# A change to a kernel

A Trainium2 kernel in Tile for eight cores. Each change is traced through the code before it is run; then its result is given, and at the end why.

## The reference

~~~python
import jax, jax.numpy as jnp
from jax import lax
import numpy as np
D_MODEL = 1024
BATCH = 1
SEQ = 1024
DEPTH = 1
N_META = 16
HEAD_DIM = 64
ATTN_HEADS = (D_MODEL // 2) // HEAD_DIM
KV_HEADS = 2
GQA_GROUP = ATTN_HEADS // KV_HEADS
ATTN_WIDTH = ATTN_HEADS * HEAD_DIM
KV_WIDTH = KV_HEADS * HEAD_DIM
LRU_WIDTH = D_MODEL // 2
LRU_BLOCKS = 8
LRU_BLOCK = LRU_WIDTH // LRU_BLOCKS
LRU_C = 8.0
CONV_WIDTH = 4
WINDOW = 128
BLOCK = 128
PAD = BLOCK - N_META
MIX_WIDTH = ATTN_WIDTH + LRU_WIDTH
IN_WIDTH = ATTN_WIDTH + 2 * KV_WIDTH + 2 * LRU_WIDTH
D_FF = 4 * D_MODEL
EPS = 1e-6
NEG = -1e30
kernel_name = "hymba_griffin_swa_sink_hybrid"
def rmsnorm(x, g):
    xf = x.astype(jnp.float32)
    y = xf * lax.rsqrt(jnp.mean(xf * xf, axis=-1, keepdims=True) + EPS)
    return (y * g.astype(jnp.float32)).astype(x.dtype)
def causal_depthwise_conv(x, w, b):
    c = x.shape[-1]
    y = lax.conv_general_dilated(
        x, w[:, None, :].astype(x.dtype), window_strides=(1,),
        padding=[(CONV_WIDTH - 1, 0)],
        dimension_numbers=("NWC", "WIO", "NWC"), feature_group_count=c)
    return y + b.astype(x.dtype)
def rg_lru(x, w_a, b_a, w_x, b_x, lam):
    bsz, t, _ = x.shape
    xb = x.reshape(bsz, t, LRU_BLOCKS, LRU_BLOCK)
    gate_r = jnp.einsum("btnc,ncd->btnd", xb, w_a).reshape(bsz, t, LRU_WIDTH) + b_a
    gate_i = jnp.einsum("btnc,ncd->btnd", xb, w_x).reshape(bsz, t, LRU_WIDTH) + b_x
    r = jax.nn.sigmoid(gate_r.astype(jnp.float32))
    i = jax.nn.sigmoid(gate_i.astype(jnp.float32))
    log_a = -LRU_C * r * jax.nn.softplus(-lam.astype(jnp.float32))
    a = jnp.exp(log_a)
    mult = jnp.sqrt(-jnp.expm1(2.0 * log_a))
    u = mult * (i * x.astype(jnp.float32))
    def combine(left, right):
        a_l, b_l = left
        a_r, b_r = right
        return a_l * a_r, a_r * b_l + b_r
    _, h = lax.associative_scan(combine, (a, u), axis=1)
    return h
def sliding_window_attention_with_sinks(q, k, v, sinks):
    bsz, t, _, _ = q.shape
    pad_cfg = ((0, 0), (PAD, 0), (0, 0), (0, 0))
    qp, kp, vp = jnp.pad(q, pad_cfg), jnp.pad(k, pad_cfg), jnp.pad(v, pad_cfg)
    tp = t + PAD
    nb = tp // BLOCK
    qb = qp.reshape(bsz, nb, BLOCK, KV_HEADS, GQA_GROUP, HEAD_DIM)
    kb = kp.reshape(bsz, nb, BLOCK, KV_HEADS, HEAD_DIM)
    vb = vp.reshape(bsz, nb, BLOCK, KV_HEADS, HEAD_DIM)
    blk_pad = ((0, 0), (1, 0), (0, 0), (0, 0), (0, 0))
    kk = jnp.concatenate([jnp.pad(kb, blk_pad)[:, :-1], kb], axis=2)
    vv = jnp.concatenate([jnp.pad(vb, blk_pad)[:, :-1], vb], axis=2)
    scale = HEAD_DIM ** -0.5
    s = jnp.einsum("bnqkgd,bnskd->bnkgqs", qb, kk,
                   preferred_element_type=jnp.float32) * scale
    blk = jnp.arange(nb)[:, None] * BLOCK
    qpos = blk + jnp.arange(BLOCK)[None, :]
    kpos = blk - BLOCK + jnp.arange(2 * BLOCK)[None, :]
    diff = qpos[:, :, None] - kpos[:, None, :]
    valid = (diff >= 0) & (diff < WINDOW) & (kpos[:, None, :] >= PAD)
    s = jnp.where(valid[None, :, None, None], s, NEG)
    sink = sinks.astype(jnp.float32).reshape(1, 1, KV_HEADS, GQA_GROUP, 1, 1)
    m = jnp.maximum(jnp.max(s, axis=-1, keepdims=True), sink)
    p = jnp.exp(s - m)
    denom = jnp.sum(p, axis=-1, keepdims=True) + jnp.exp(sink - m)
    o = jnp.einsum("bnkgqs,bnskd->bnqkgd", (p / denom).astype(v.dtype), vv)
    return o.reshape(bsz, tp, ATTN_WIDTH)[:, PAD:]
def setup_float32(seed: int = 0) -> dict:
    key = jax.random.key(0)
    ks = jax.random.split(key, 20)
    f32 = jnp.float32
    def nrm(k, shape, scale):
        return jax.random.normal(k, shape, f32) * scale
    u = jax.random.uniform(ks[10], (DEPTH, LRU_WIDTH), f32, 0.9, 0.999)
    a0 = u ** (1.0 / LRU_C)
    lru_lambda = jnp.log(a0) - jnp.log1p(-a0)
    return {
        "x": nrm(ks[0], (BATCH, SEQ, D_MODEL), 1.0),
        "meta_tokens": nrm(ks[1], (N_META, D_MODEL), 1.0),
        "g_pre_mix": 1.0 + nrm(ks[2], (DEPTH, D_MODEL), 0.05),
        "w_in": nrm(ks[3], (DEPTH, D_MODEL, IN_WIDTH), D_MODEL ** -0.5),
        "conv_w": nrm(ks[4], (DEPTH, CONV_WIDTH, LRU_WIDTH), CONV_WIDTH ** -0.5),
        "conv_b": nrm(ks[5], (DEPTH, LRU_WIDTH), 0.01),
        "w_a": nrm(ks[6], (DEPTH, LRU_BLOCKS, LRU_BLOCK, LRU_BLOCK), LRU_BLOCK ** -0.5),
        "b_a": nrm(ks[7], (DEPTH, LRU_WIDTH), 0.01),
        "w_x": nrm(ks[8], (DEPTH, LRU_BLOCKS, LRU_BLOCK, LRU_BLOCK), LRU_BLOCK ** -0.5),
        "b_x": nrm(ks[9], (DEPTH, LRU_WIDTH), 0.01),
        "lru_lambda": lru_lambda,
        "attn_sinks": nrm(ks[11], (DEPTH, ATTN_HEADS), 0.5),
        "w_out": nrm(ks[12], (DEPTH, MIX_WIDTH, D_MODEL), MIX_WIDTH ** -0.5),
        "g_post_mix": 1.0 + nrm(ks[13], (DEPTH, D_MODEL), 0.05),
        "g_pre_ffn": 1.0 + nrm(ks[14], (DEPTH, D_MODEL), 0.05),
        "w_ff1": nrm(ks[15], (DEPTH, D_MODEL, D_FF), D_MODEL ** -0.5),
        "w_ff2": nrm(ks[16], (DEPTH, D_FF, D_MODEL), D_FF ** -0.5),
        "g_post_ffn": 1.0 + nrm(ks[17], (DEPTH, D_MODEL), 0.05),
    }
def reference_float32(x, meta_tokens, g_pre_mix, w_in, conv_w, conv_b, w_a, b_a, w_x, b_x,
              lru_lambda, attn_sinks, w_out, g_post_mix, g_pre_ffn, w_ff1, w_ff2,
              g_post_ffn):
    bsz = x.shape[0]
    meta = jnp.broadcast_to(meta_tokens[None].astype(x.dtype), (bsz, N_META, D_MODEL))
    h = jnp.concatenate([meta, x], axis=1)
    t = h.shape[1]
    split_at = [ATTN_WIDTH, ATTN_WIDTH + KV_WIDTH, ATTN_WIDTH + 2 * KV_WIDTH,
                ATTN_WIDTH + 2 * KV_WIDTH + LRU_WIDTH]
    for l in range(DEPTH):
        u = rmsnorm(h, g_pre_mix[l])
        z = u @ w_in[l]
        q, k, v, xr, yr = jnp.split(z, split_at, axis=-1)
        attn = sliding_window_attention_with_sinks(
            q.reshape(bsz, t, ATTN_HEADS, HEAD_DIM),
            k.reshape(bsz, t, KV_HEADS, HEAD_DIM),
            v.reshape(bsz, t, KV_HEADS, HEAD_DIM),
            attn_sinks[l])
        xr = causal_depthwise_conv(xr, conv_w[l], conv_b[l])
        hr = rg_lru(xr, w_a[l], b_a[l], w_x[l], b_x[l], lru_lambda[l])
        rec = (jax.nn.gelu(yr.astype(jnp.float32)) * hr).astype(h.dtype)
        mix = jnp.concatenate([attn.astype(h.dtype), rec], axis=-1) @ w_out[l]
        h = h + rmsnorm(mix, g_post_mix[l])
        u = rmsnorm(h, g_pre_ffn[l])
        f = jnp.square(jax.nn.relu(u @ w_ff1[l])) @ w_ff2[l]
        h = h + rmsnorm(f, g_post_ffn[l])
    return h[:, N_META:]
_drawn_inputs = setup_float32
def setup_float32(seed=0):
    import zlib
    import numpy as np
    out = dict(_drawn_inputs(seed))
    spreads = {}
    factors = {'b_a': 33.567, 'b_x': 25.66, 'attn_sinks': 8.0}
    for name, (base, spread) in spreads.items():
        noise = np.random.default_rng([zlib.crc32(name.encode()), seed]).standard_normal(out[name].shape)
        drawn = base * np.exp(spread * noise) if base else spread * noise
        out[name] = __import__('jax').numpy.asarray(drawn.astype(out[name].dtype))
    for name, factor in factors.items():
        out[name] = (out[name] * factor).astype(out[name].dtype)
    return out
def setup_inputs():
    return {k: jnp.asarray(v).astype(jnp.bfloat16) for k, v in setup_float32(0).items()}
def reference(**inputs):
    out = reference_float32(**{k: v.astype(jnp.float32) for k, v in inputs.items()})
    return jax.tree.map(lambda v: v.astype(jnp.bfloat16), out)
~~~

## The kernel

This version passes the check below. Parts that the changes do not touch are left out, as marked.

~~~python
import concourse.bass as bass
import concourse.tile as tile
from concourse import mybir
from concourse.libnrt import (
    CoreAddress,
    get_dma_mask_from_physical,
    logical_to_physical_core_id,
)
from concourse.masks import make_identity
BF = mybir.dt.bfloat16
F32 = mybir.dt.float32
ACT = mybir.ActivationFunctionType
OP = mybir.AluOpType
AX = mybir.AxisListType
# ... lines 15 to 19 left out
N_ARMS = 512
# ... lines 21 to 27 stand in the diff
        "conv_w": (None, None, "hbm"),
        "conv_b": (None, "hbm"),
        "w_a": (None, "hbm", None, None),
        "b_a": (None, "hbm"),
# ... lines 32 to 38 left out
def _route(arm, r):
# ... lines 40 to 53 left out
def kernel(tc, ins, outs):
# ... lines 55 to 59 left out
    ):
        _body(tc, nc, ins, outs, const, work, psum)
def _body(tc, nc, ins, outs, const, work, psum):
    out = outs[0][0]
    x_in = ins["x"][0]
# ... lines 65 to 77 stand in the diff
    w_yr = const.tile([128, 8, 256], BF, name="w_yr")
    w_q = const.tile([128, 8, 256], BF, name="w_q")
    w_k = const.tile([128, 8, 128], BF, name="w_k")
# ... lines 81 to 85 left out
    before = const.tile([128, 8], F32, name="before")
# ... lines 87 to 91 left out
    vec = const.tile([20, 128], BF, name="vec")
# ... lines 93 to 111 stand in the diff
    w2 = ins["w_ff2"][0].rearrange("(k p) d -> p k d", p=128)
    nc.vector.memset(xh[0][0:112, :], 0.0)
    with tc.manual_schedule(engines={SP}):
        for arm in tc.SwitchCoreId([SP], n=N_ARMS):
            r = arm.logical % 8
            g, p = r // 2, r % 2
            for w in range(2):
# ... lines 119 to 124 left out
                if w == 0:
                    for dst, src in (
                        (vec[0:8, :], ins["g_pre_mix"][0].rearrange("(k p) -> k p", p=128)),
                        (vec[8:10, :], ins["lru_lambda"][0].rearrange("(t p) -> t p", p=128)),
                        (vec[10:18, :], ins["conv_w"][0].rearrange("w (t p) -> (w t) p", p=128)),
                        (vec[18:20, :], ins["conv_b"][0].rearrange("(t p) -> t p", p=128)),
                        (wa[:], ins["w_a"][0].rearrange("(t i) c d -> (i c) t d", i=2)),
                        (wx[:], ins["w_x"][0].rearrange("(t i) c d -> (i c) t d", i=2)),
# ... lines 133 to 142 stand in the diff
                    out=wo[:, 2 * half : 2 * half + 2, :],
                    in_=w_out[lo : lo + 256, :].rearrange("(k p) d -> p k d", p=128),
                )
        nc.sync.dma_start(out=gom[:], in_=ins["g_post_mix"][0:1, :].to_broadcast([128, 1024]))
# ... lines 147 to 150 left out
        for d in range(2):
            for c in range(0, 16, 2):
                cols = slice(d * 512, d * 512 + 512)
                pieces.append((ff2[c // 4][:, c % 4 : c % 4 + 2, cols], w2[:, c : c + 2, cols]))
        sent = []
        for dst, src in pieces:
            one = nc.sync.dma_start(out=dst, in_=src)
            if len(sent) >= DEPTH:
                tc.add_manual_dep(
                    one.ins, sent[-DEPTH].ins.name,
                    mybir.DependencyInfo(mybir.DependencyClass.Sync, mybir.DependencyReason.DATA),
                    reason="short queue",
# ... lines 163 to 177 stand in the diff
    gpmf, cbf = vf[:, 0:8], vf[:, 18:20]
    gpff = const.tile([128, 8], F32, name="gpff")
    c4 = const.tile([128, 2], F32, name="c4")
    diag = const.tile([128, 2, 4, 128], BF, name="diag")
    sinkf = const.tile([128, 4], F32, name="sinkf")
    nsink = const.tile([128, 4], F32, name="nsink")
    nmask = const.tile([128, 8], F32, name="nmask")
    nmates = const.tile([128, 8], F32, name="nmates")
    def stt(out, in0, scalar, in1, op0, op1):
        nc.vector.scalar_tensor_tensor(out=out, in0=in0, scalar=scalar, in1=in1, op0=op0, op1=op1)
    def ts(out, in0, s1, s2, op0, op1=None):
        kw = {} if op1 is None else dict(op1=op1)
        nc.vector.tensor_scalar(out=out, in0=in0, scalar1=s1, scalar2=s2, op0=op0, **kw)
    def tt(out, in0, in1, op):
        nc.vector.tensor_tensor(out=out, in0=in0, in1=in1, op=op)
    def mm(out, lhs, rhs, first, last):
        nc.tensor.matmul(out, lhs, rhs, start=first, stop=last)
# ... lines 195 to 198 left out
        for _ in range(14):
# ... lines 200 to 211 left out
        for dst, src in ((wab, wa), (wxb, wx)):
# ... lines 213 to 229 left out
        for arm in tc.SwitchCoreId([POOL], n=N_ARMS):
# ... lines 231 to 244 left out
    def ffn_params():
        vt2 = ps("vt2", 0, (128, 8), BF)
        nc.tensor.transpose(vt2[:], vec2[:], ident[0:8, 0:8])
        nc.vector.tensor_copy(gpff[:], vt2[:])
    def sumsq(eng, src, dst):
        n = src.shape[1]
        if eng is nc.scalar:
            nc.scalar.activation(j1[:, 0:n], src, ACT.Square, accum_out=dst)
        else:
            nc.vector.tensor_tensor_reduce(
                out=j2[:, 0:n], in0=src, in1=src, scale=1.0, scalar=0.0,
                op0=OP.mult, op1=OP.add, accum_out=dst,
            )
    def rstd32(a, b, name):
# ... lines 259 to 262 left out
        else:
            ts(e[:], a, b, 1024 * EPS, OP.add, OP.add)
        r = work.tile([128, n], F32, name=f"r_{name}", tag=f"r{n}", bufs=4)
        nc.gpsimd.tensor_tensor(out=r[:], in0=e[:], in1=mhalf[:, 0:n], op=OP.pow)
# ... lines 267 to 273 stand in the diff
        for i, k in enumerate(ks):
            nc.tensor.transpose(p[:, i, :], src[:, k * 128 : k * 128 + 128], ident[:])
        return p
    def scale_dve(dst, p, gain):
        n = p.shape[1]
        tt(dst, p, gain[:, 0:n].unsqueeze(2).to_broadcast([128, n, 128]), OP.mult)
    def scale_act(dst, p, gain):
        for i in range(p.shape[1]):
            nc.scalar.activation(dst[:, i, :], p[:, i, :], ACT.Copy, scale=gain[:, i : i + 1])
# ... lines 283 to 332 stand in the diff
                self.w, self.n = w, f"w{w}"
                n = self.n
                self.uta = work.tile([128, 5, 256], BF, name=f"uta_{n}", tag="uta")
                self.utb = work.tile([128, 3, 256], BF, name=f"utb_{n}", tag="utb")
            def u(self, k, lo, hi):
# ... lines 338 to 362 stand in the diff
                for t in range(2):
                    for k in range(8):
                        mm(zv[:, t, :], w_xr[:, k, t * 128 : t * 128 + 128], self.u(k, 109, 256), k == 0, k == 7)
                self.xr = self.f("xr", [128, 2, 147], BF, 2)
                nc.scalar.copy(self.xr[:], zv)
            def conv(self):
                zc = ps(f"zc_{self.n}", self.w)
                zv = zc[:, 0:288].rearrange("p (t c) -> p t c", t=2)
# ... lines 371 to 376 stand in the diff
            def gates(self):
                th = []
                for what, wb, bias in (("r", wab, ba), ("i", wxb, bx)):
                    zg = ps(f"zg{what}_{self.n}", self.w)
# ... lines 381 to 387 stand in the diff
                self.thr, self.thi = th
            def decay(self):
# ... lines 390 to 397 stand in the diff
                nc.scalar.activation(self.a[:], self.ylog[:], ACT.Exp)
            def decay2(self):
                self.a1 = self.f("a1", [128, 2, 144])
                stt(self.a1[:], self.a[:], 1.0, self.ic[:], OP.add, OP.mult)
                self.cum = self.f("cum", [128, 2, 144])
                for t in range(2):
                    nc.vector.tensor_tensor_scan(
# ... lines 405 to 414 stand in the diff
                self.hl = self.f("hl", [128, 2, 144])
                for t in range(2):
                    nc.vector.tensor_tensor_scan(
                        self.hl[:, t, :], self.a[:, t, :], u[:, t, :], 0.0, op0=OP.mult, op1=OP.add
# ... lines 419 to 422 left out
            def exchange(self):
                w = self.w
                inc = cc.remote_dma_broadcast_einops(
                    ag[w][:], self.ex[:].rearrange("p t e -> p (t e)"), remote_sem=s_ag[w],
                    repeat="R p f -> S p R f",
                )
                cc.wait_inc(s_ag[w], inc, acquire=[ag[w][:]])
            def fold(self, keep, skip, init, name):
# ... lines 431 to 439 left out
                for t in range(2):
                    nc.vector.tensor_tensor_scan(
                        st[:, t, :], am[:, :, t], hm[:, :, t],
                        0.0 if init is None else init[:, t, 7:8], op0=OP.mult, op1=OP.add,
# ... lines 444 to 460 stand in the diff
                self.gy = self.f("gy", [128, 2, 128])
                stt(self.gy[:].rearrange("p t c -> p (t c)"), self.yin[:], 1.0, self.zy_, OP.add, OP.mult)
            def gated(self):
                self.g1 = self.f("g1", [128, 2, 128])
# ... lines 465 to 494 stand in the diff
                for i in range(2):
                    s = ps(f"s{i}_{self.n}", self.w)
                    rows = slice(i * 64, i * 64 + 64)
                    for j in range(2):
                        o = s[:, j * 256 : j * 256 + 256]
# ... lines 500 to 523 stand in the diff
                tt(self.den[:], self.den[:], self.es[:], OP.add)
                rd = self.f("rd", [128, 4], bufs=2)
                nc.vector.reciprocal(out=rd[:], in_=self.den[:])
# ... lines 527 to 555 left out
            def states(self):
                h0 = self.fold(before, nmask, carry[0], f"in_{self.n}")
                self.rec = self.f("rec", [128, 2, 128], BF, 2)
                for t in range(2):
                    stt(self.rec[:, t, :], self.g2[:, t, :], h0[:, t, 7:8], self.g1[:, t, :], OP.mult, OP.add)
            def carry_on(self):
# ... lines 562 to 586 stand in the diff
                rr = rstd32(ssh[:], None, "f" + self.n)
                self.rr = rr
            def hstats2(self):
                self.r2 = const.tile([128, 1], F32, name=f"r2_{self.n}")
                ts(self.r2[:], self.rr[:], self.rr[:], 1024.0, OP.mult, OP.mult)
        class Ffn:
            def __init__(self, m):
                self.m, self.w, self.n = m, m.w, m.n
# ... lines 595 to 609 stand in the diff
                if cs[0] == 0:
                    self.z[i] = acc(f"z2{i}_{self.n}", hi - lo)
# ... lines 612 to 784 stand in the diff
~~~

## The check

Each version is built for the chip and then run in the instruction-level simulator with its race detector on. The run must end, and the outputs must be finite and agree with the reference within bounds. A version can fail by a data race, a semaphore race, a deadlock, NaN or inf, wrong values, a read of memory that it has not written, or a refusal by the build. The simulator fills memory that was never written with NaN and refuses most reads of bytes that still belong to an earlier tile. Tile gives a tile its slot at its first write; tiles of one tag take their slots in the order in which the code first writes them, while other ready work may be reordered; a deadlock over slots is found when the kernel is built. The race detector takes semaphore waits and drains, with what follows from them, as order. Queue order serves between TensorE's matmuls and transposes, except in the row-tile case below; on another engine it does not order a compute instruction's write after an earlier compute instruction's read, whatever the distance. It also counts as data races, when nothing orders them, two engines on one PSUM bank and 32-partition quadrant, reads included; two matmuls from different row tiles of one tiling mode into one bank and quadrant; and two Pool instructions in which different Q7 cores both read or both write the same 16 partitions, the cores being counted from each operand's start partition. A wait on an engine's compute instruction covers its earlier compute instructions. Most reads of SBUF or PSUM bytes last written under another tensor's name are refused, padding included.

## Change 1, to the kernel above

~~~diff
--- before.py
+++ after.py
@@ -21,7 +21,6 @@
 GROUP = [list(range(8))]
 NEG = -1e30
 EPS = 1e-6
-LN_QUARTER = -1.3862943611198906
 DEPTH = 4
 def input_shard_spec():
     return {
@@ -65,13 +64,15 @@
     w_in = ins["w_in"][0].rearrange("(k p) c -> p k c", p=128)
     w_out = ins["w_out"][0]
     def ps(name, w, shape=(128, 512), dtype=F32):
-        return psum.tile(list(shape), dtype, name=name, tag=f"g{w}", bufs=3 - w)
+        return psum.tile(list(shape), dtype, name=name, tag=f"g{w}", bufs=3)
     def acc(name, n=512, dtype=F32):
-        return psum.tile([128, n], dtype, name=name, tag="acc", bufs=3)
+        return psum.tile([128, n], dtype, name=name, tag="acc", bufs=2)
     ag = [const.tile([128, 8, 4], F32, name=f"ag{w}") for w in range(2)]
     mrx = [[const.tile([128, 512], BF, name=f"mrx{w}{d}") for d in range(2)] for w in range(2)]
-    frx = [[const.tile([128, 512], BF, name=f"frx{w}{d}") for d in range(2)] for w in range(2)]
-    orx = [const.tile([128, 3, 1024], BF, name=f"orx{w}") for w in range(2)]
+    frx = [
+        [const.tile([128, n], BF, name=f"frx{w}{d}") for d, n in enumerate((512, 256, 256))] for w in range(2)
+    ]
+    orx = [[const.tile([128, 3, 512], BF, name=f"orx{w}{d}") for d in range(2)] for w in range(2)]
     xo = [const.tile([128, 1024], BF, name=f"xo{w}") for w in range(2)]
     xh = [const.tile([128, 1024], BF, name=f"xh{w}") for w in range(2)]
     w_xr = const.tile([128, 8, 256], BF, name="w_xr")
@@ -93,19 +94,21 @@
     vec2 = const.tile([8, 128], BF, name="vec2")
     wa = const.tile([128, 2, 64], BF, name="wa")
     wx = const.tile([128, 2, 64], BF, name="wx")
-    ba = const.tile([1, 256], BF, name="ba")
-    bx = const.tile([1, 256], BF, name="bx")
+    ba = const.tile([128, 256], BF, name="ba")
+    bx = const.tile([128, 256], BF, name="bx")
     sink = const.tile([128, 4], BF, name="sink")
     wab = const.tile([128, 2, 128], BF, name="wab")
     wxb = const.tile([128, 2, 128], BF, name="wxb")
     gom = const.tile([128, 1024], BF, name="gom")
     gof = const.tile([128, 1024], BF, name="gof")
+    nc.vector.memset(ba[:], 0.0)
+    nc.vector.memset(bx[:], 0.0)
     nc.vector.memset(wab[:], 0.0)
     nc.vector.memset(wxb[:], 0.0)
     ld2 = nc.gpsimd.dma_start
     nc.scalar.activation(warm[:], warm[:], ACT.Softplus)
-    ld2(out=ba[:], in_=ins["b_a"][:, :])
-    ld2(out=bx[:], in_=ins["b_x"][:, :])
+    ld2(out=ba[0:1, :], in_=ins["b_a"][:, :])
+    ld2(out=bx[0:1, :], in_=ins["b_x"][:, :])
     ld2(out=sink[:], in_=ins["attn_sinks"][0:1, :].to_broadcast([128, 4]))
     ld2(out=vec2[:], in_=ins["g_pre_ffn"][0].rearrange("(k p) -> k p", p=128))
     w1 = ins["w_ff1"][0].rearrange("(k p) f -> p k f", p=128)
@@ -133,10 +136,10 @@
                     ):
                         nc.sync.dma_start(out=dst, in_=src)
                     nc.sync.dma_start(out=w_xr[:], in_=w_in[:, :, 768 + p * 256 : 1024 + p * 256])
-                    nc.sync.dma_start(out=w_k[:, :, 0:64], in_=w_in[:, :, 512 + p * 64 : 576 + p * 64])
                     nc.sync.dma_start(out=w_v[:], in_=w_in[:, :, 640 + p * 64 : 704 + p * 64])
                     nc.sync.dma_start(out=w_q[:], in_=w_in[:, :, p * 256 : 256 + p * 256])
-                    nc.sync.dma_start(out=w_yr[:], in_=w_in[:, :, 1280 + p * 256 : 1536 + p * 256])
+                    nc.sync.dma_start(out=w_k[:, :, 0:64], in_=w_in[:, :, 512 + p * 64 : 576 + p * 64])
+            nc.sync.dma_start(out=w_yr[:], in_=w_in[:, :, 1280 + p * 256 : 1536 + p * 256])
             for half in range(2):
                 lo = half * 512 + p * 256
                 nc.sync.dma_start(
@@ -163,15 +166,12 @@
                 )
             sent.append(one)
         nc.sync.dma_start(out=gof[:], in_=ins["g_post_ffn"][0:1, :].to_broadcast([128, 1024]))
-    ones = const.tile([1, 144], BF, name="ones")
+    ones = const.tile([128, 144], BF, name="ones")
     nc.vector.memset(ones[:], 1.0)
     mhalf = const.tile([128, 2], F32, name="mhalf")
     nc.vector.memset(mhalf[:], -0.5)
     zero = const.tile([128, 144], F32, name="zero")
     nc.vector.memset(zero[:], 0.0)
-    tiny = const.tile([128, 2], F32, name="tiny")
-    nc.vector.memset(tiny[:, 0:1], 1e-37)
-    nc.vector.memset(tiny[:, 1:2], LN_QUARTER)
     j1 = const.tile([128, 1024], BF, name="j1")
     j2 = const.tile([128, 1024], BF, name="j2")
     vf = const.tile([128, 20], F32, name="vf")
@@ -267,7 +267,7 @@
         return r
     def turn(src, w, name, ks):
         n = len(ks)
-        if w == 0 and n < 5:
+        if w == 0 and n < 4:
             p = acc(f"p_{name}", n * 128, BF)[:].rearrange("p (k c) -> p k c", k=n)
         else:
             p = ps(f"p_{name}", w, (128, n, 128), BF)[:]
@@ -283,50 +283,57 @@
     LO, HI = list(range(5)), list(range(5, 8))
     with tc.collective(
         replica_groups=GROUP,
-        shared_outs=[t[:] for t in (*ag, *mrx[0], *mrx[1], *frx[0], *frx[1], *orx)],
-        sems=12,
+        shared_outs=[t[:] for t in (*ag, *mrx[0], *mrx[1], *frx[0], *frx[1], *orx[0], *orx[1])],
+        sems=16,
     ) as cc, tc.manual_schedule(engines={PE, ACTE, DVE, POOL}):
-        s_ag, s_mix, s_f, s_out = (
-            cc.sems[0:2], (cc.sems[2:4], cc.sems[4:6]), (cc.sems[6:8], cc.sems[8:10]), cc.sems[10:12]
-        )
+        s_ag = cc.sems[0:2]
+        s_mix = (cc.sems[2:4], cc.sems[4:6])
+        s_f = (cc.sems[6:9], cc.sems[9:12])
+        s_out = (cc.sems[12:14], cc.sems[14:16])
         class PairNorm:
-            def __init__(self, rx, sems, gain, res, dst, name):
-                self.rx, self.sems, self.gain, self.res, self.dst, self.name = rx, sems, gain, res, dst, name
-                self.ss = work.tile([128, 2], F32, name=f"ssp_{name}", tag="ssp")
-                self.mp, self.mix, self.mg = [None] * 2, [None] * 2, [None] * 2
-            def evict(self, d, zs, scale=None):
-                mp = work.tile([128, 512], BF, name=f"mp{d}_{self.name}", tag=f"mp{d}", bufs=1)
-                for i, z in enumerate(zs):
-                    o = mp[:, i * 256 : i * 256 + z.shape[1]]
-                    if i == 0:
-                        nc.scalar.activation(o, z[:], ACT.Copy, scale=1.0 if scale is None else scale[:])
-                    elif scale is None:
-                        nc.vector.tensor_copy(o, z[:])
-                    else:
-                        ts(o, z[:], scale[:], None, OP.mult)
-                self.mp[d] = mp
-            def swap(self, d):
+            def __init__(self, widths, rx, sems, gain32, res, dst, name):
+                self.cols, lo = [], 0
+                for n in widths:
+                    self.cols.append(slice(lo, lo + n))
+                    lo += n
+                self.rx, self.sems, self.gain, self.res, self.dst, self.name = rx, sems, gain32, res, dst, name
+                k = len(widths)
+                self.ss = work.tile([128, k], F32, name=f"ssp_{name}", tag=f"ssp{k}")
+                self.mp, self.mix, self.mg = [None] * k, [None] * k, [None] * k
+            def tile(self, what, d):
+                n = self.cols[d].stop - self.cols[d].start
+                return work.tile([128, n], BF, name=f"{what}{d}_{self.name}", tag=f"{what}{d}_{n}", bufs=1)
+            def evict(self, d, z, eng, scale=None):
+                mp = self.mp[d] = self.tile("mp", d)
+                if eng is nc.scalar:
+                    nc.scalar.activation(mp[:], z[:], ACT.Copy, scale=1.0 if scale is None else scale[:])
+                elif scale is None:
+                    nc.vector.tensor_copy(mp[:], z[:])
+                else:
+                    ts(mp[:], z[:], scale[:], None, OP.mult)
+            def send(self, d):
                 for arm in tc.SwitchCoreId([POOL], n=N_ARMS):
                     cc.remote_dma(
                         self.rx[d][:], self.mp[d][:], remote_sem=self.sems[d],
                         **_route(arm, arm.logical % 8 ^ 1),
                     )
+            def wait(self, d):
                 cc.wait_inc(self.sems[d], 16, acquire=[self.rx[d][:]], expected_ns=1200)
             def add(self, d):
-                self.mix[d] = work.tile([128, 512], BF, name=f"mix{d}_{self.name}", tag=f"mix{d}", bufs=1)
+                self.mix[d] = self.tile("mix", d)
                 tt(self.mix[d][:], self.mp[d][:], self.rx[d][:], OP.add)
                 sumsq(nc.scalar, self.mix[d][:], self.ss[:, d : d + 1])
             def weigh(self, d):
-                self.mg[d] = work.tile([128, 512], BF, name=f"mg{d}_{self.name}", tag=f"mg{d}", bufs=1)
-                tt(self.mg[d][:], self.mix[d][:], self.gain[:, d * 512 : d * 512 + 512], OP.mult)
+                self.mg[d] = self.tile("mg", d)
+                tt(self.mg[d][:], self.mix[d][:], self.gain[:, self.cols[d]], OP.mult)
+            def part(self):
+                tt(self.ss[:, 1:2], self.ss[:, 0:1], self.ss[:, 1:2], OP.add)
             def rstd(self):
-                self.r = rstd32(self.ss[:, 0:1], self.ss[:, 1:2], self.name)
-            def scale32(self):
-                self.r32 = work.tile([128, 1], F32, name=f"r32_{self.name}", tag="r32")
-                ts(self.r32[:], self.r[:], 32.0, None, OP.mult)
+                k = len(self.cols)
+                self.r = rstd32(self.ss[:, k - 2 : k - 1], self.ss[:, k - 1 : k], self.name)
             def finish(self, d):
-                c = slice(d * 512, d * 512 + 512)
-                stt(self.dst[:, c], self.mg[d][:], self.r32[:], self.res[:, c], OP.mult, OP.add)
+                c = self.cols[d]
+                stt(self.dst[:, c], self.mg[d][:], self.r[:], self.res[:, c], OP.mult, OP.add)
         carry = [None]
         class Mixer:
             def __init__(self, w):
@@ -338,25 +345,34 @@
                 return self.uta[:, k, lo:hi] if k < 5 else self.utb[:, k - 5, lo:hi]
             def f(self, tag, shape, dtype=F32, bufs=1):
                 return work.tile(list(shape), dtype, name=f"{tag}_{self.n}", tag=tag, bufs=bufs)
-            def stats_dve(self):
-                self.ssx = self.f("ssx", [128, 2], bufs=2)
-                sumsq(nc.vector, xh[self.w][:], self.ssx[:, 1:2])
-            def stats_act(self):
-                sumsq(nc.scalar, xo[self.w][:], self.ssx[:, 0:1])
-            def rstd(self):
-                self.rx = rstd32(self.ssx[:], None, "x" + self.n)
-            def normed(self):
-                self.xs = []
-                for i, src in enumerate((xo[self.w], xh[self.w])):
-                    xs = self.f(f"xs{i}", [128, 1024], BF)
-                    ts(xs[:], src[:], self.rx[:, i : i + 1], 32.0, OP.mult, OP.mult)
-                    self.xs.append(xs)
-            def flip(self, i):
+            def own_stats(self):
+                self.ss = [self.f(f"ss{i}", [128, 2], bufs=2) for i in range(2)]
+                sumsq(nc.scalar, xo[self.w][:], self.ss[0][:, 0:1])
+                self.r = [None, None]
+            def own_rstd(self):
+                self.r[0] = rstd32(self.ss[0][:, 0:1], None, "o" + self.n)
+            def halo_stats(self):
+                sumsq(nc.scalar, xh[self.w][:, 0:512], self.ss[1][:, 0:1])
+                sumsq(nc.vector, xh[self.w][:, 512:1024], self.ss[1][:, 1:2])
+            def halo_rstd(self):
+                self.r[1] = rstd32(self.ss[1][:, 0:1], self.ss[1][:, 1:2], "h" + self.n)
+            def normed(self, i, eng):
+                xs = self.f(f"xs{i}", [128, 1024], BF)
+                eng.tensor_scalar(
+                    out=xs[:], in0=(xo, xh)[i][self.w][:], scalar1=self.r[i][:], scalar2=32.0,
+                    op0=OP.mult, op1=OP.mult,
+                )
+                setattr(self, f"xs{i}", xs)
+            def turn(self, i):
+                xs = getattr(self, f"xs{i}")
+                setattr(self, f"pa{i}", turn(xs, self.w, f"a{i}{self.n}", LO))
+                setattr(self, f"pb{i}", turn(xs, self.w, f"b{i}{self.n}", HI))
+            def turned_dve(self, i):
                 c = slice(128 - 128 * i, 256 - 128 * i)
-                pa = turn(self.xs[i], self.w, f"a{i}{self.n}", LO)
-                pb = turn(self.xs[i], self.w, f"b{i}{self.n}", HI)
-                scale_dve(self.uta[:, :, c], pa, gpmf)
-                scale_act(self.utb[:, :, c], pb, gpmf[:, 5:8])
+                scale_dve(self.uta[:, :, c], getattr(self, f"pa{i}"), gpmf)
+            def turned_act(self, i):
+                c = slice(128 - 128 * i, 256 - 128 * i)
+                scale_act(self.utb[:, :, c], getattr(self, f"pb{i}"), gpmf[:, 5:8])
             def zx(self):
                 self.zx_ = ps(f"zx_{self.n}", self.w)
                 zv = self.zx_[:, 0:294].rearrange("p (t c) -> p t c", t=2)
@@ -371,6 +387,9 @@
                 for t in range(2):
                     for j in range(4):
                         mm(zv[:, t, :], diag[:, t, j, :], self.xr[:, t, j : j + 144], j == 0, j == 3)
+                self.zc_ = zv
+            def conv2(self):
+                zv = self.zc_
                 self.xc = self.f("xc", [128, 2, 144], BF, 2)
                 for t in range(2):
                     ts(self.xc[:, t, :], zv[:, t, :], cbf[:, t : t + 1], None, OP.add)
@@ -381,7 +400,7 @@
                     zv = zg[:, 0:288].rearrange("p (t c) -> p t c", t=2)
                     for t in range(2):
                         mm(zv[:, t, :], wb[:, t, :], self.xc[:, t, :], True, False)
-                        mm(zv[:, t, :], bias[0:1, t * 128 : t * 128 + 128], ones[:], False, True)
+                        mm(zv[:, t, :], bias[:, t * 128 : t * 128 + 128], ones[:], False, True)
                     x = self.f(f"th{what}", [128, 2, 144])
                     nc.scalar.activation(x[:], zv, ACT.Tanh, scale=0.5)
                     th.append(x)
@@ -390,8 +409,10 @@
                 self.ylog = self.f("ylog", [128, 2, 144])
                 for t in range(2):
                     ts(self.ylog[:, t, :], self.thr[:, t, :], 1.0, c4[:, t : t + 1], OP.add, OP.mult)
+            def decay_ic(self):
                 self.ic = self.f("ic", [128, 2, 144])
                 stt(self.ic[:], self.thi[:], 1.0, self.xc[:], OP.add, OP.mult)
+            def decay_act(self):
                 self.tn = self.f("tn", [128, 2, 144])
                 nc.scalar.activation(self.tn[:], self.ylog[:], ACT.Tanh, scale=0.5)
                 self.a = self.f("a", [128, 2, 144])
@@ -405,10 +426,8 @@
                         self.cum[:, t, :], self.a[:, t, :], zero[:], 1.0, op0=OP.mult, op1=OP.add
                     )
             def root(self):
-                ln = self.f("ln", [128, 2, 144])
-                nc.scalar.activation(ln[:], self.tn[:], ACT.Ln, bias=tiny[:, 0:1], scale=-1.0)
                 self.rt = self.f("root", [128, 2, 144])
-                nc.scalar.activation(self.rt[:], ln[:], ACT.Exp, bias=tiny[:, 1:2], scale=0.5)
+                nc.scalar.activation(self.rt[:], self.tn[:], ACT.Sqrt, scale=-0.0625)
             def scan(self):
                 u = self.f("u", [128, 2, 144])
                 tt(u[:], self.rt[:], self.a1[:], OP.mult)
@@ -444,17 +463,21 @@
                     )
                 return st
             def zy(self):
-                self.zy_ = acc(f"zy_{self.n}")[:, 0:256]
+                self.zy_ = ps(f"zy_{self.n}", self.w)[:, 0:256]
                 for t in range(2):
                     for k in range(8):
                         mm(
                             self.zy_[:, t * 128 : t * 128 + 128], w_yr[:, k, t * 128 : t * 128 + 128],
                             self.u(k, 128, 256), k == 0, k == 7,
                         )
-                ysq = self.f("ysq", [128, 256])
-                nc.scalar.activation(ysq[:], self.zy_, ACT.Square, scale=(0.044715 * 0.7978845608028654) ** 0.5)
+            def ysq(self):
+                self.ysq_ = self.f("ysq", [128, 256])
+                nc.scalar.activation(
+                    self.ysq_[:], self.zy_, ACT.Square, scale=(0.044715 * 0.7978845608028654) ** 0.5
+                )
+            def yin_(self):
                 self.yin = self.f("yin", [128, 256])
-                stt(self.yin[:], ysq[:], 0.7978845608028654, self.zy_, OP.add, OP.mult)
+                stt(self.yin[:], self.ysq_[:], 0.7978845608028654, self.zy_, OP.add, OP.mult)
             def gate(self):
                 nc.scalar.activation(self.yin[:], self.yin[:], ACT.Tanh)
             def gate2(self):
@@ -465,30 +488,34 @@
                 nc.gpsimd.tensor_tensor(out=self.g1[:], in0=self.hl[:, :, 16:144], in1=self.gy[:], op=OP.mult)
                 self.g2 = self.f("g2", [128, 2, 128])
                 nc.gpsimd.tensor_tensor(out=self.g2[:], in0=self.cum[:, :, 16:144], in1=self.gy[:], op=OP.mult)
-            def zkv(self):
-                z = acc(f"zkv_{self.n}")
-                for k in range(8):
-                    mm(z[:, 0:256], w_k[:, k, :], self.u(k, 0, 256), k == 0, k == 7)
+            def zv(self):
+                z = self.zkv_ = acc(f"zkv_{self.n}")
                 for b in range(2):
                     for k in range(8):
                         mm(
                             z[:, 256 + b * 64 : 320 + b * 64], self.u(k, b * 128, b * 128 + 128), w_v[:, k, :],
                             k == 0, k == 7,
                         )
+            def zk(self):
+                for k in range(8):
+                    mm(self.zkv_[:, 0:256], w_k[:, k, :], self.u(k, 0, 256), k == 0, k == 7)
+            def kt_(self):
                 self.kt = self.f("kt", [128, 256], BF, 2)
-                nc.scalar.copy(self.kt[:], z[:, 0:256])
+                nc.vector.tensor_copy(self.kt[:], self.zkv_[:, 0:256])
+            def v_(self):
                 self.v = self.f("v", [128, 2, 64], BF, 2)
-                nc.scalar.copy(self.v[:], z[:, 256:384].rearrange("p (b d) -> p b d", b=2))
-            def zq(self):
-                z = acc(f"zq_{self.n}")
-                for t in range(2):
-                    for k in range(8):
-                        mm(
-                            z[:, t * 128 : t * 128 + 128], w_q[:, k, t * 128 : t * 128 + 128],
-                            self.u(k, 128, 256), k == 0, k == 7,
-                        )
+                nc.scalar.copy(self.v[:], self.zkv_[:, 256:384].rearrange("p (b d) -> p b d", b=2))
+            def zq(self, t):
+                if t == 0:
+                    self.zq_ = acc(f"zq_{self.n}")
+                for k in range(8):
+                    mm(
+                        self.zq_[:, t * 128 : t * 128 + 128], w_q[:, k, t * 128 : t * 128 + 128],
+                        self.u(k, 128, 256), k == 0, k == 7,
+                    )
+            def qt_(self):
                 self.qt = self.f("qt", [128, 2, 128], BF, 2)
-                nc.scalar.copy(self.qt[:], z[:, 0:256].rearrange("p (t c) -> p t c", t=2))
+                nc.scalar.copy(self.qt[:], self.zq_[:, 0:256].rearrange("p (t c) -> p t c", t=2))
             def scores(self):
                 self.rm = self.f("rm", [128, 4], bufs=2)
                 self.sc = []
@@ -500,24 +527,25 @@
                         mm(o, self.qt[rows, j, :], self.kt[rows, :], True, False)
                         mm(o, ident[:], mask[self.w][:], False, True)
                     self.sc.append(s)
-            def maxima(self):
-                for i in range(2):
-                    nc.vector.tensor_reduce(
-                        out=self.rm[:, 2 * i : 2 * i + 2], in_=self.sc[i][:].rearrange("p (j c) -> p j c", j=2),
-                        axis=AX.X, op=OP.max,
-                    )
-                self.nm = self.f("nm", [128, 4], bufs=2)
-                stt(self.nm[:], self.rm[:], -0.125, nsink[:], OP.mult, OP.min)
-                self.sm = self.f("sm", [128, 4], bufs=2)
-                tt(self.sm[:], sinkf[:], self.nm[:], OP.add)
-            def exps(self):
-                self.den = self.f("den", [128, 4], bufs=2)
-                self.pr = self.f("pr", [128, 4, 256], BF)
-                for h in range(4):
+            def maxima(self, i):
+                if i == 0:
+                    self.nm = self.f("nm", [128, 4], bufs=2)
+                    self.sm = self.f("sm", [128, 4], bufs=2)
+                    self.den = self.f("den", [128, 4], bufs=2)
+                    self.pr = self.f("pr", [128, 4, 256], BF)
+                c = slice(2 * i, 2 * i + 2)
+                nc.vector.tensor_reduce(
+                    out=self.rm[:, c], in_=self.sc[i][:].rearrange("p (j c) -> p j c", j=2), axis=AX.X, op=OP.max
+                )
+                stt(self.nm[:, c], self.rm[:, c], -0.125, nsink[:, c], OP.mult, OP.min)
+            def exps(self, i):
+                for h in range(2 * i, 2 * i + 2):
                     nc.scalar.activation(
-                        self.pr[:, h, :], self.sc[h // 2][:, h % 2 * 256 : h % 2 * 256 + 256], ACT.Exp,
+                        self.pr[:, h, :], self.sc[i][:, h % 2 * 256 : h % 2 * 256 + 256], ACT.Exp,
                         bias=self.nm[:, h : h + 1], scale=0.125, accum_out=self.den[:, h : h + 1],
                     )
+            def sink_(self):
+                tt(self.sm[:], sinkf[:], self.nm[:], OP.add)
                 self.es = self.f("es", [128, 4], bufs=2)
                 nc.scalar.activation(self.es[:], self.sm[:], ACT.Exp)
             def probs(self):
@@ -562,25 +590,24 @@
                 carry[0] = self.fold(mates, nmates, None, "all")
             def project(self, part):
                 if part == 0:
-                    self.zm = [acc(f"zm{i}_{self.n}", n) for i, n in enumerate((512, 256, 256))]
+                    self.zm = [acc(f"zm{i}_{self.n}") for i in range(2)]
                 src = self.rec if part else self.cat
-                for z, lo, hi in zip(self.zm, (0, 512, 768), (512, 768, 1024)):
+                for z, lo, hi in zip(self.zm, (0, 512), (512, 1024)):
                     for c in range(2):
                         mm(z[:], src[:, c, :], wo[:, 2 * part + c, lo:hi], part == 0 and c == 0, part == 1 and c == 1)
             def norm(self):
                 w = self.w
                 self.h = const.tile([128, 1024], BF, name=f"h_{self.n}")
-                self.pn = PairNorm(mrx[w], s_mix[w], gom, xo[w], self.h, "m" + self.n)
-                self.hta = const.tile([128, 5, 128], BF, name=f"hta_{self.n}")
-                self.htb = const.tile([128, 3, 128], BF, name=f"htb_{self.n}")
+                self.pn = PairNorm((512, 512), mrx[w], s_mix[w], gom, xo[w], self.h, "m" + self.n)
+                self.hta = const.tile([128, 4, 128], BF, name=f"hta_{self.n}")
+                self.htb = const.tile([128, 4, 128], BF, name=f"htb_{self.n}")
             def hflip(self):
                 pa = turn(self.h, self.w, f"ha{self.n}", [0, 1, 2, 3])
                 pb = turn(self.h, self.w, f"hb{self.n}", [4, 5, 6, 7])
-                scale_dve(self.hta[:, 0:4, :], pa, gpff)
-                scale_dve(self.hta[:, 4:5, :], pb[:, 0:1, :], gpff[:, 4:5])
-                scale_act(self.htb[:], pb[:, 1:4, :], gpff[:, 5:8])
+                scale_act(self.hta[:], pa, gpff)
+                scale_dve(self.htb[:], pb, gpff[:, 4:8])
             def ht(self, k):
-                return self.hta[:, k, :] if k < 5 else self.htb[:, k - 5, :]
+                return self.hta[:, k, :] if k < 4 else self.htb[:, k - 4, :]
             def hstats(self):
                 ssh = self.f("ssh", [128, 1], bufs=2)
                 sumsq(nc.scalar, self.h[:], ssh[:])
@@ -595,15 +622,16 @@
                 self.act = const.tile([128, 16, 128], BF, name=f"act_{self.n}")
                 self.fin = const.tile([128, 1024], BF, name=f"fin_{self.n}")
                 self.z = [None] * 3
+                self.zf = [None] * 4
             def up(self, i):
                 z = ps(f"zf{i}_{self.n}", 0, (128, 4, 128))
                 for j in range(4):
                     for k in range(8):
                         mm(z[:, j, :], ff1[i][:, k, j * 128 : j * 128 + 128], self.m.ht(k), k == 0, k == 7)
-                self.zf = z
+                self.zf[i] = z
             def relu2(self, i):
                 rl = work.tile([128, 4, 128], F32, name=f"rl{i}_{self.n}", tag="rl")
-                nc.scalar.activation(rl[:], self.zf[:], ACT.Relu)
+                nc.scalar.activation(rl[:], self.zf[i][:], ACT.Relu)
                 tt(self.act[:, i * 4 : i * 4 + 4, :], rl[:], rl[:], OP.mult)
             def down(self, i, cs=range(16)):
                 lo, hi = ((0, 512), (512, 768), (768, 1024))[i]
@@ -612,173 +640,232 @@
                 for c in cs:
                     mm(self.z[i][:], self.act[:, c, :], ff2[c // 4][:, c % 4, lo:hi], c == 0, c == 15)
             def norm(self):
-                self.pn = PairNorm(frx[self.w], s_f[self.w], gof, self.m.h, self.fin, "e" + self.n)
-            def deliver(self):
-                w, fin = self.w, self.fin
+                self.pn = PairNorm((512, 256, 256), frx[self.w], s_f[self.w], gof, self.m.h, self.fin, "e" + self.n)
+            def deliver(self, d):
+                w, fin, rx, sem = self.w, self.fin, orx[self.w][d], s_out[self.w][d]
+                c = slice(d * 512, d * 512 + 512)
                 for arm in tc.SwitchCoreId([POOL, SP], n=N_ARMS):
                     r_ = arm.logical % 8
                     g, p = r_ // 2, r_ % 2
                     if r_ == 0:
-                        nc.sync.dma_start(out=out[w * 512 : w * 512 + 128, :], in_=fin[:])
+                        nc.sync.dma_start(out=out[w * 512 : w * 512 + 128, c], in_=fin[:, c])
                         total = sum(_n_engines(arm, s, 0) for s in range(2, 8))
-                        cc.wait_inc(s_out[w], total, acquire=[orx[w][:]])
+                        cc.wait_inc(sem, total, acquire=[rx[:]])
                         nc.sync.dma_start(
-                            out=out[w * 512 + 128 : w * 512 + 512, :].rearrange("(g p) d -> p g d", p=128),
-                            in_=orx[w][:],
+                            out=out[w * 512 + 128 : w * 512 + 512, c].rearrange("(g p) d -> p g d", p=128),
+                            in_=rx[:],
                         )
                     elif g:
                         rows = slice(p * 64, p * 64 + 64)
-                        cc.remote_dma(
-                            orx[w][rows, g - 1, :], fin[rows, :], remote_sem=s_out[w], **_route(arm, 0)
-                        )
+                        cc.remote_dma(rx[rows, g - 1, :], fin[rows, c], remote_sem=sem, **_route(arm, 0))
         A, B = Mixer(0), Mixer(1)
-        A.stats_dve()
-        A.stats_act()
-        A.rstd()
+        def gain32(g):
+            nc.gpsimd.tensor_scalar(out=g[:], in0=g[:], scalar1=32.0, scalar2=None, op0=OP.mult)
+        A.own_stats()
+        A.own_rstd()
+        A.halo_stats()
+        A.halo_rstd()
+        A.normed(0, nc.vector)
         vec_params()
+        A.normed(1, nc.vector)
         conv_params(0, nc.gpsimd)
-        build_masks()
-        A.normed()
-        A.flip(0)
-        A.flip(1)
+        A.turn(0)
+        A.turn(1)
+        for i in range(2):
+            A.turned_dve(i)
+            A.turned_act(i)
         conv_params(1, nc.vector)
         gate_params()
+        build_masks()
         A.zx()
-        A.zkv()
+        A.zv()
         A.conv()
-        A.zq()
+        B.own_stats()
+        A.conv2()
+        B.halo_stats()
+        A.zq(0)
         A.gates()
+        A.zk()
+        A.zq(1)
+        B.own_rstd()
+        B.halo_rstd()
+        B.normed(0, nc.gpsimd)
+        B.normed(1, nc.gpsimd)
+        A.decay()
+        A.decay_ic()
+        A.decay_act()
+        A.kt_()
+        A.qt_()
+        A.v_()
+        A.root()
         late_params()
         A.zy()
         A.scores()
-        A.decay()
-        A.gate()
         A.decay2()
-        A.gate2()
-        A.maxima()
-        A.root()
+        A.maxima(0)
+        A.ysq()
+        B.turn(0)
+        B.turn(1)
         A.scan()
         A.exchange()
+        A.yin_()
+        A.gate()
+        A.maxima(1)
+        A.gate2()
         A.gated()
-        B.stats_dve()
-        A.exps()
-        B.stats_act()
+        gain32(gom)
+        A.exps(0)
+        A.exps(1)
+        A.sink_()
+        B.turned_dve(0)
+        B.turned_dve(1)
+        B.turned_act(0)
         A.probs()
         A.turned()
-        B.rstd()
-        B.normed()
+        B.turned_act(1)
         A.attend()
-        ffn_params()
         A.project(0)
         A.states()
         A.project(1)
         A.norm()
-        A.pn.evict(0, A.zm[0:1])
-        A.pn.evict(1, A.zm[1:3])
-        A.pn.swap(0)
-        A.pn.swap(1)
-        B.flip(0)
-        B.flip(1)
+        A.pn.evict(0, A.zm[0], nc.scalar)
+        A.pn.evict(1, A.zm[1], nc.vector)
+        A.pn.send(0)
+        A.pn.send(1)
+        A.pn.wait(0)
+        A.pn.wait(1)
+        ffn_params()
         B.zx()
+        B.zv()
+        B.conv()
         A.pn.add(0)
+        A.pn.add(1)
+        B.conv2()
+        B.zq(0)
         A.pn.weigh(0)
-        A.pn.add(1)
         A.pn.rstd()
         A.pn.weigh(1)
-        B.zkv()
-        B.conv()
-        A.pn.scale32()
+        B.gates()
+        B.zk()
+        B.zq(1)
         A.pn.finish(0)
         A.pn.finish(1)
         A.hflip()
-        A.carry_on()
-        B.zq()
+        B.kt_()
+        B.decay()
+        B.decay_ic()
+        B.qt_()
+        B.v_()
+        B.zy()
         FA = Ffn(A)
         FA.up(0)
-        B.gates()
-        FA.relu2(0)
-        A.hstats()
-        A.hstats2()
-        B.zy()
+        B.decay_act()
+        B.root()
+        B.decay2()
         B.scores()
-        B.decay()
-        B.gate()
+        B.ysq()
         FA.up(1)
-        B.decay2()
-        B.gate2()
-        B.maxima()
-        B.root()
         B.scan()
         B.exchange()
+        B.yin_()
+        FA.relu2(0)
+        B.gate()
+        B.maxima(0)
+        B.maxima(1)
+        B.gate2()
         B.gated()
+        A.carry_on()
+        B.exps(0)
+        B.exps(1)
+        B.sink_()
         FA.relu2(1)
-        B.exps()
         B.probs()
         FA.up(2)
-        FA.relu2(2)
         B.turned()
         FA.up(3)
         B.attend()
+        FA.relu2(2)
+        A.hstats()
+        A.hstats2()
+        gain32(gof)
         FA.relu2(3)
         B.project(0)
         B.states()
         B.project(1)
         B.norm()
-        B.pn.evict(0, B.zm[0:1])
-        B.pn.evict(1, B.zm[1:3])
-        B.pn.swap(0)
-        B.pn.swap(1)
+        B.pn.evict(0, B.zm[0], nc.scalar)
+        B.pn.evict(1, B.zm[1], nc.vector)
+        B.pn.send(0)
+        B.pn.send(1)
+        B.pn.wait(0)
+        B.pn.wait(1)
         FA.down(0)
         B.pn.add(0)
         B.pn.weigh(0)
         B.pn.add(1)
         B.pn.rstd()
         B.pn.weigh(1)
-        B.pn.scale32()
         B.pn.finish(0)
         B.pn.finish(1)
         FA.norm()
-        FA.pn.evict(0, FA.z[0:1], A.r2)
-        FA.pn.swap(0)
+        FA.pn.evict(0, FA.z[0], nc.scalar, A.r2)
+        FA.pn.send(0)
+        FA.pn.wait(0)
         B.hflip()
         FA.down(1)
-        FA.down(2)
         B.hstats()
         B.hstats2()
-        FA.pn.evict(1, FA.z[1:3], A.r2)
-        FA.pn.swap(1)
+        FA.pn.add(0)
+        FA.pn.weigh(0)
+        FA.pn.evict(1, FA.z[1], nc.scalar, A.r2)
+        FA.pn.send(1)
+        FA.pn.wait(1)
+        FA.down(2)
+        FA.pn.evict(2, FA.z[2], nc.scalar, A.r2)
+        FA.pn.send(2)
+        FA.pn.wait(2)
         FB = Ffn(B)
         FB.up(0)
-        FA.pn.add(0)
-        FA.pn.weigh(0)
+        FA.pn.add(1)
+        FA.pn.part()
+        FA.pn.weigh(1)
         FB.relu2(0)
         FB.up(1)
-        FA.pn.add(1)
+        FA.pn.add(2)
         FA.pn.rstd()
-        FA.pn.weigh(1)
-        FA.pn.scale32()
-        FA.pn.finish(0)
-        FA.pn.finish(1)
-        FA.deliver()
+        FA.pn.weigh(2)
         FB.relu2(1)
+        for d in range(3):
+            FA.pn.finish(d)
+        FA.deliver(0)
+        FA.deliver(1)
         FB.up(2)
         FB.relu2(2)
         FB.up(3)
         FB.relu2(3)
         FB.down(0)
         FB.norm()
-        FB.pn.evict(0, FB.z[0:1], B.r2)
-        FB.pn.swap(0)
+        FB.pn.evict(0, FB.z[0], nc.scalar, B.r2)
+        FB.pn.send(0)
+        FB.pn.wait(0)
         FB.pn.add(0)
         FB.pn.weigh(0)
         FB.down(1)
+        FB.pn.evict(1, FB.z[1], nc.scalar, B.r2)
+        FB.pn.send(1)
+        FB.pn.wait(1)
+        FB.pn.add(1)
+        FB.pn.part()
+        FB.pn.weigh(1)
         FB.down(2)
-        FB.pn.evict(1, FB.z[1:3], B.r2)
-        FB.pn.swap(1)
-        FB.pn.add(1)
+        FB.pn.evict(2, FB.z[2], nc.scalar, B.r2)
+        FB.pn.send(2)
+        FB.pn.wait(2)
+        FB.pn.add(2)
         FB.pn.rstd()
-        FB.pn.weigh(1)
-        FB.pn.scale32()
+        FB.pn.weigh(2)
         FB.pn.finish(0)
+        FB.deliver(0)
         FB.pn.finish(1)
-        FB.deliver()
+        FB.pn.finish(2)
+        FB.deliver(1)
~~~

### Trace

1. Hunks in diff order.
 - `LN_QUARTER` and `tiny` go.
 - `ps` gets `bufs=3` for both tags, `acc` gets 2.
 - `frx` becomes 512/256/256, `orx` splits into column halves, `sems` goes from 12 to 16.
 - `ba`, `bx` and `ones` grow to 128 partitions, with zero memsets.
 - The `w_k` load moves later, and `w_yr` leaves the `w == 0` branch.
 - `turn` uses `acc` only for n < 4.
 - `PairNorm` takes widths, splits `swap` into `send`/`wait`, adds `part`, and drops `scale32` for `gain32`.
 - `Mixer` stages are split: stats per half, `conv2`, `decay_ic`, `decay_act`, `zv`/`zk`, `zq(t)`, halved `maxima`/`exps`. `root` uses Sqrt and `zy` moves to `ps`.
 - `zm` becomes two tiles and `hta`/`htb` become 4+4. `zf` becomes a list, `deliver` works per half, and the main order is rewritten.

2. PSUM space. g0, g1 and acc take 3 + 3 + 2 = 8 banks; before it was 3 + 2 + 3 = 8. The largest tile is 128 x 512 fp32, one 2 KiB bank. It fits.

3. Can two `acc` slots deadlock? The order is p_b0, p_b1 (A.turn), zkv_A, zq_A, then zm0_A, zm1_A, zkv_B, zq_B, zm0_B, zm1_B, z20, z21, z22 of FA, then those of FB.
 - zkv_A needs `A.turned_act(0)`, which precedes it on ACT.
 - zm0_A and zm1_A need `kt_`, `qt_` and `v_`; all precede them.
 - zkv_B needs `evict(0, A.zm[0], nc.scalar)` and zq_B needs the DVE evict. Both come before `B.zv`.
 - z22 of FA needs z20 evicted: `FA.pn.evict(0, ...)` stands above `FA.down(2)`.
 - FB.down(0) takes z21's slot, long evicted.

 The body of `attend` is left out. An `acc` tile there would be read into `cat` before `project` uses it, so no cycle is visible.

4. Can g1 deadlock at `B.turn`? w = 1 puts pa0, pb0, pa1 and pb1 all in g1: four tiles, three slots. pb1 waits on PE for pa0, freed by `B.turned_dve(0)`.
 - Ahead of that on DVE stand `A.scan`, `yin_`, `maxima(1)`, `gate2` and `sink_`. These need `A.zy` and `A.scores`, already issued on PE before `B.turn(0)`.
 - ACT's `ysq`, `gate` and `exps` need the same. No DVE item before it needs `A.turned`, the next PE block.
 - `B.turned_dve(1)` reads pa1, written before pb1.

 PE stalls here, but the wait ends.

5. g0 after `zy` moved there: zx(0), zc(1), zgr(2), zgi(0), zy(1), s0(2), s1(0). s0 needs the thr tanh and s1 the thi tanh, both in `A.gates` on ACT earlier. Whatever slot `A.turned` might take, zy is freed by `ysq`, `yin_` and `gate2`, and s0 by `maxima(0)` and `exps(0)`; all stand before `A.probs`. Later come vt2, ha, hb, zf0 to zf3: zf3 follows zf0, freed by `FA.relu2(0)`, which stands before `up(3)`. The `zf` list keeps zf0 reachable after `up(1)`; that new name is what makes the delayed `relu2(0)` right.

6. Accumulation bits. In zkv, `zv` completes both of its groups before `zk` starts its own. The Trainium skill's PSUM page says a first matmul clears bits over the bank, not data, so finished columns survive. `zq(0)` and `zq(1)` are likewise sequential.

7. The bias matmul is now K = 128: `bias[:, ...]` has row 0 from DMA and rows 1..127 from `memset(ba[:], 0.0)`. The product with ones gives row 0 alone, with no unwritten partition.

8. Sqrt: `scale=-0.0625` on tn gives sqrt(-tn)/4, what exp(0.5 ln(-tn) + ln(1/4)) gave. Is the argument ever negative? tn comes from ylog = (thr + 1)·c4; thr + 1 is not negative and the old Ln already took -tn, so tn is at most 0. At tn = 0 the result is zero. With a1 = (1 + a)·ic the product stays the same.

9. Gains. `gain32(gom)` runs once on Pool before both `A.pn.weigh` and `B.pn.weigh`; `gain32(gof)` before `FA.pn.weigh(0)`. Times 32 is exact in bf16, and `finish` then uses `self.r` alone. The operands are SBUF, legal for Pool. The wait for gof's load cannot cycle through the printed SP loads.

10. Sums. For k = 3, `part` folds column 0 into column 1 and `rstd` takes columns 1 and 2; both FA and FB call `part` after `add(1)`. For k = 2 it takes 0 and 1. `own_rstd` reads only column 0, the one written.

11. One-buffer tags. mp0_512 is used by A.pn, B.pn, FA.pn and FB.pn. Each next `evict(0)` follows the previous `add(0)` in code, and the add waits on data already sent. mg0_512: `FA.pn.weigh(0)` follows `B.pn.finish(0)`, and `FB.pn.weigh(0)` follows `FA.pn.finish`. mp1_256 and mp2_256 are freed by `FA.pn.add(1)` and `add(2)`. The new tags add about 3 KiB while `ln` and `tiny` free over 1 KiB; the growth is small.

12. Semaphores. s_f takes 6:9 and 9:12, s_out 12:14 and 14:16: sixteen, all distinct, and each receives one stage. `wait` expects 16 as before. In `deliver` the call `_n_engines(arm, s, 0)` is unchanged, so it should count the same; its body is left out. Each receive buffer is written once, so no later sender overtakes a reader. Sending both halves before waiting is symmetric between partners.

13. Moved reads. `A.decay` now precedes `late_params()`. Does `late_params` write `c4`? Its body is left out. `warm` preloads Softplus at the start, which suits an early `c4`, but the printed lines do not settle it. `nsink` and `sinkf` are read in `maxima(0)` and `sink_`, after `late_params`. `build_masks` still precedes `scores`. `gpff` is written by `ffn_params` before `hflip`. `A.carry_on` moves behind `B.gated` but still precedes `B.states`, which reads `carry[0]`.

14. `w_yr` at the `for half` indent still runs once per arm with `p` defined. `B.normed` on Pool rewrites xs0/xs1 after `A.turn`; Tile tracks that release. `nm`, `den` and `pr` are written by halves before `sink_` and `probs` read them whole.

15. Weighing: no printed line leads to a fault. The riskiest access is the fourth g1 tile at `B.turn(1)`, closed by `B.turned_dve(0)`, which depends on nothing later on PE. What remains is the unseen writer of `c4` and the left-out attention body. The forecast is a pass.

Verdict before the run: it passes the check (chance of passing: 77 in 100).

### Result

The version passed the check.

## Why change 1 passed

A near version gave wrong values:

~~~text
AssertionError: relative error 3.717636e-01 > 2e-2
assert 0.37176360396003527 < 0.02
~~~

From that version to this one:

~~~diff
--- before.py
+++ after.py
@@ -623,4 +623,5 @@
                 self.fin = const.tile([128, 1024], BF, name=f"fin_{self.n}")
                 self.z = [None] * 3
+                self.zf = [None] * 4
             def up(self, i):
                 z = ps(f"zf{i}_{self.n}", 0, (128, 4, 128))
@@ -628,8 +629,8 @@
                     for k in range(8):
                         mm(z[:, j, :], ff1[i][:, k, j * 128 : j * 128 + 128], self.m.ht(k), k == 0, k == 7)
-                self.zf = z
+                self.zf[i] = z
             def relu2(self, i):
                 rl = work.tile([128, 4, 128], F32, name=f"rl{i}_{self.n}", tag="rl")
-                nc.scalar.activation(rl[:], self.zf[:], ACT.Relu)
+                nc.scalar.activation(rl[:], self.zf[i][:], ACT.Relu)
                 tt(self.act[:, i * 4 : i * 4 + 4, :], rl[:], rl[:], OP.mult)
             def down(self, i, cs=range(16)):
~~~

The easiest place to break is the new order `FA.up(0)`, `FA.up(1)`, `FA.relu2(0)`, `FA.relu2(1)`, `FA.up(2)`, `FA.up(3)`, `FA.relu2(2)`, `FA.relu2(3)`. Two `up` calls now precede the first read. `self.zf[i] = z` with `self.zf[i][:]` keeps each tile under its own index, so `relu2(0)` still reads zf0.

The near version has `self.zf = z`. By the code, `relu2(0)` and `relu2(1)` then both read zf1, and `relu2(2)` and `relu2(3)` both read zf3. Blocks 0 and 2 of A's `act` repeat blocks 1 and 3, and `down` multiplies them with the wrong rows of `ff2`. Every value is finite and written, and Tile orders each read after its matmuls, so only the comparison objects: "relative error 3.717636e-01 > 2e-2". FB alternates `up(i)` and `relu2(i)`, so its half is likely right; the message does not split the error.

The earlier passing kernel had `self.zf = z` too. It was protected by its order: each `FA.relu2(i)` came before the next `FA.up`.

The rule comes from the code: a Python attribute names the last tile assigned to it. The instructions themselves would compute the same wrong blocks on a chip (not run).

The trace in hindsight. The forecast was right. Step 5 decided it: the list "keeps zf0 reachable after `up(1)`", which is exactly what the near version lacks. Step 15 nevertheless named the fourth g1 tile as the riskiest place.

The freeing argument of step 5 needs only tiles three apart.

The result settles step 13's doubt over `c4` before `late_params()`, and the unseen `attend` in step 3. Those two, with `_n_engines` in step 12 and `A.turned` in step 5, rested on left-out lines. The recounted sums hold: 8 banks, 16 semaphores, 3 KiB of new tags.

To carry over. When a change in issue order puts a second producer call before the first consumer call, check whether the helper keeps its tile in one attribute or one per index; a single attribute silently hands the consumer the later tile.
